# A change to a kernel

A Trainium2 kernel in raw Bass. Each change is traced through the code before it is run; then its result is given, and at the end why.

## The inputs

From the reference program:

~~~python
D_MODEL = 1024
BATCH = 1
SEQ = 512
DEPTH = 1
DEC_BATCH = 8
DEC_SEQ = 1
PAST_LEN = 4096
PAGE_SIZE = 128
MLSTM_HEADS = 4
MLSTM_WIDTH = D_MODEL
MLSTM_HEAD_DIM = MLSTM_WIDTH // MLSTM_HEADS
CHUNK = 128
S5_WIDTH = D_MODEL // 2
S5_GROUP = 16
S5_GROUPS = S5_WIDTH // S5_GROUP
S5_STATE = 64
D_FF = -(-(8 * D_MODEL) // (3 * 256)) * 256
P_TOTAL = 4 * MLSTM_WIDTH + 2 * MLSTM_HEADS + S5_WIDTH + 2 * D_MODEL
EPS = 1e-6
kernel_name = "mlstm_s5_gated_hybrid_step"
~~~

The reference program's inputs, by name, type and shape:

~~~text
x_prompt: float32 [1, 512, 1024]
x_sample: float32 [8, 1, 1024]
state_mlstm_C: float32 [1, 8, 4, 256, 256]
state_mlstm_n: float32 [1, 8, 4, 256]
state_mlstm_m: float32 [1, 8, 4]
state_s5_re: float32 [1, 8, 32, 64]
state_s5_im: float32 [1, 8, 32, 64]
norm_mix_g: float32 [1, 1024]
w_in: float32 [1, 1024, 6664]
b_in: float32 [1, 6664]
mlstm_norm_g: float32 [1, 1024]
w_a: float32 [1, 1024, 1024]
s5_A_re: float32 [1, 32, 64]
s5_A_im: float32 [1, 32, 64]
s5_log_dt: float32 [1, 32]
s5_B_re: float32 [1, 32, 64, 16]
s5_B_im: float32 [1, 32, 64, 16]
s5_C_re: float32 [1, 32, 16, 64]
s5_C_im: float32 [1, 32, 16, 64]
s5_D: float32 [1, 512]
w_glu: float32 [1, 512, 512]
b_glu: float32 [1, 512]
w_b: float32 [1, 512, 1024]
w_out: float32 [1, 1024, 1024]
norm_ffn_g: float32 [1, 1024]
w_ff1: float32 [1, 1024, 2816]
w_ff3: float32 [1, 1024, 2816]
w_ff2: float32 [1, 2816, 1024]
norm_final_g: float32 [1024]
~~~

## The kernel

This version passes the check below. Parts that the changes do not touch are left out, as marked.

~~~python
from contextlib import ExitStack
import concourse.bass as bass
from concourse import mybir
F32 = mybir.dt.float32
F32R = mybir.dt.float32r
ALU = mybir.AluOpType
ACT = mybir.ActivationFunctionType
P = 128
D = 1024
KC = D // P
SEQ, NS = 512, 8
T = SEQ + NS
HALVES = ((0, 256), (256, 264))
H, DH = 4, 256
NE = DH // P
SC = SEQ // P
F_TILES = 22
L = 8
NB = SEQ // L
LEVELS = 6
PAIRS = 4
NCOL = 1 + NB + NS
U = 1024
RING = 3
# ... lines 25 to 72 left out
class At:
    def __init__(self, static, coef=0, i=None):
        self.static, self.coef, self.i = static, coef, i
    def plus(self, k):
        return At(self.static + k, self.coef, self.i)
    def val(self, scale=1, add=0):
        v = self.static * scale + add
        return v if self.i is None else self.coef * scale * self.i + v
    def slot(self):
        return self.static % RING
    def visits(self):
        return At(self.static // RING, self.coef // RING, self.i)
# ... lines 85 to 97 left out
    def do(self, ins):
        self.add(ins)
        self.settle()
def build(nc, wst, xt, small, apar, vbias, c0, y_o, cp_o, mp_o, s5p_o, cs_o, ns_o, ms_o, s5s_o):
# ... lines 102 to 105 left out
    with ctx:
# ... lines 107 to 119 left out
        raw = [sb(f"raw{s}", [P, U]) for s in range(RING)]
        WH = [sb(f"w_high{s}", [P, U], F32R) for s in range(RING)]
        WL = [sb(f"w_low{s}", [P, U], F32R) for s in range(RING)]
        ones = sb("ones", [P, P])
# ... lines 124 to 132 left out
        HH = sb("h_high", [P, KC, T], F32R)
        at_hl = cursor[0]
        HL = sb("h_low", [P, KC, T], F32R)
        x_sq = sb("x_sq", [P, KC, T], at=at_hl)
# ... lines 137 to 183 left out
        UQ = sb("u_by_step", [P, PAIRS, 2, NB + NS])
# ... lines 185 to 209 left out
        X = sb("x_tokens", [P, KC, T], at=at_cs)
# ... lines 211 to 213 left out
        gate_w = sb("gate_weights", [P, KC, 64], at=at_kt + 2112 * 2)
# ... lines 215 to 217 left out
        tp = [sb(f"s5_setup{k}", [P, 272], at=at_os + 3328 + 1088 * k) for k in range(7)]
# ... lines 219 to 274 left out
        G = ctx.enter_context(nc.psum_tensor("G", [P, 4, 512], F32))
        Q = ctx.enter_context(nc.psum_tensor("Q", [P, 4, 512], F32))
        A, B = 0, 2
# ... lines 278 to 283 left out
        x_in = [sem(f"x_in{k}") for k in range(4)]
        gb_in, par_in, sm_in = sem("gb_in"), sem("par_in"), sem("sm_in")
        w_in = [sem(f"w_in{s}") for s in range(RING)]
        w_hi, w_lo = sem("w_hi"), sem("w_lo")
        unit_done = sem("unit_done")
        sq_ready, sq_added, sq_summed, uq_clear, uq_used, packed = sem("sq_ready"), sem("sq_added"), sem("sq_summed"), sem("uq_clear"), sem("uq_used"), sem("packed")
# ... lines 290 to 292 left out
        xg_ready, hh_ready, hl_ready = sem("xg_ready"), sem("hh_ready"), sem("hl_ready")
        consts, rows_in, flog, gates_ready = sem("consts"), sem("rows_in"), sem("flog"), sem("gates_ready")
        r24_raw, r24_ready, cols_done = sem("r24_raw"), sem("r24_ready"), sem("cols_done")
        s5_dt, s5_arg, s5_ang, s5_trig = sem("s5_dt"), sem("s5_arg"), sem("s5_ang"), sem("s5_trig")
# ... lines 297 to 371 left out
        def tokens_in(i):
            return slice(P * i, P * i + P) if i < SC else slice(T - P, T)
# ... lines 374 to 382 left out
        def _(sp):
            for k in range(4):
                sp.dma_start(X[:, 2 * k:2 * k + 2, :], xt[:, 2 * k:2 * k + 2, :]).then_inc(x_in[k], 16)
            def load(n, unit=None):
                unit = n.val() if unit is None else unit
                sp.dma_start(raw[n.slot()][:], wst[bass.ds(unit, 1)].rearrange("a p n -> (a p) n")).then_inc(w_in[n.slot()], 16)
# ... lines 389 to 391 left out
            with sp.Fori(1, FIRST_FILL // RING) as i:
                for s in range(RING):
                    sp.wait_ge(w_lo, RING * i + s - RING + 1)
                    load(At(s, RING, i))
            for n in range(FIRST_FILL // RING * RING, AFTER_FILL):
                sp.wait_ge(w_lo, n - RING + 1)
                load(At(n), FILL[n - FIRST_FILL] if n >= FIRST_FILL else n)
            with sp.Fori(AFTER_FILL // RING, (N_FF - 4) // RING) as i:
                for s in range(RING):
                    sp.wait_ge(w_lo, RING * i + s - RING + 1)
# ... lines 402 to 411 left out
            sp.wait_ge(w_lo, n - RING + 1)
            load(At(n))
            sp.wait_ge(unit_done, N_OUT)
            load_a21(0)
            for n in range(N_FF - 3, N_FF):
                sp.wait_ge(w_lo, n - RING + 1)
                load(At(n))
            sp.wait_ge(w_lo, N_FF - 2)
            load_a11(0)
            load_a21(1)
            sp.wait_ge(w_lo, N_FF - 1)
            load_a12(0)
            sp.wait_ge(w_lo, N_FF)
            load_a22(0)
            for r in range(1, NR):
# ... lines 427 to 429 left out
                sp.wait_ge(w_lo, before + 5)
                load_a11(r)
                sp.wait_ge(w_lo, before + 6)
                if r + 1 < NR:
                    load_a21(r + 1)
                sp.wait_ge(w_lo, before + 7)
                load_a22(r)
            for count, (half, m) in enumerate(scale_order):
                sp.wait_ge(y_dve, count + 1)
                sp.dma_start(y_o[:, m, (H0, H1)[half]], X1[:, m, (H0, H1)[half]]).then_inc(y_out, 16)
        @block.scalar
        def _(act):
            def copy(out, in_, **kw):
                return act.activation(out, in_, ACT.Copy, **kw)
            def high(n):
                act.wait_ge(w_in[n.slot()], n.visits().val(16, 16))
                copy(WH[n.slot()][:], raw[n.slot()][:]).then_inc(w_hi, 1)
            def after(n):
                act.wait_ge(unit_done, n.val(1, 1))
                high(n.plus(RING))
# ... lines 450 to 474 stand in the diff
            act.activation(tp[5][:], tp[3][:], ACT.Sin, bias=half_pi[:, 0:1], scale=-1.0).then_inc(s5_trig, 1)
            after(At(1))
            act.wait_ge(hp_ready, 1)
            ub = YS[:, 0, 0:SEQ].rearrange("p (t b) -> p b t", t=L)
            for half in range(2):
                act.activation(ub[:, 32 * half:32 * half + 32, :], G[:, B + half, 0:256].rearrange("p (b t) -> p b t", t=L),
                               ACT.Identity, bias=par_of(0, "bias")[:, 0:1])
            act.activation(YS[:, 0, SEQ:T], G[:, B + 1, 256:264], ACT.Identity, bias=par_of(0, "bias")[:, 0:1]).then_inc(u_ready, 1)
            after(At(2))
            act.wait_ge(rows_in, 1)
            act.activation(gt[2][:], gt[2][:], ACT.Exp, scale=-1.0).then_inc(flog, 1)
            act.wait_ge(flog, 1)
            act.activation(gt[2][:], gt[2][:], ACT.Ln, bias=1.0).then_inc(flog, 1)
            def take_q(e):
                lo, hi = (G[:, B, 0:256], G[:, B + 1, 0:264]) if e == 0 else (Q[:, 0, 0:256], Q[:, 1, 0:264])
                bias = par_of(0, "bias")[:, 3 + e:4 + e]
                act.wait_ge(unit_done, N_MIX + 4 + e)
# ... lines 492 to 494 left out
            def first_uq(jj):
                ut, r = YS[:, 0, 0:SEQ].rearrange("p (h q b) -> p h q b", h=2, q=4), slice(32 * jj, 32 * jj + 32)
                for q in range(4):
                    copy(UQ[32 * q:32 * q + 32, jj, :, 0:NB], ut[r, :, q, :])
                return copy(UQ[96:128, jj, 1, NB:NB + NS], YS[r, 0, SEQ:T])
# ... lines 500 to 509 left out
            def gate(g, m):
                act.wait_ge(unit_done, gate_at(g, m) + 1)
# ... lines 512 to 516 left out
                high(At(gate_at(g, m) + RING))
            def glu(m):
# ... lines 519 to 522 left out
                pair = A if m % 2 == 0 else B
                act.activation(sg[:, m, 0:256], G[:, pair, 0:256], ACT.Sigmoid, bias=b_glu[:, m:m + 1])
                act.activation(sg[:, m, 256:T], G[:, pair + 1, 0:264], ACT.Sigmoid, bias=b_glu[:, m:m + 1]).then_inc(y2_raw, 1)
            def take_v(h, e):
                if e == 0:
                    act.wait_ge(v0_done, h + 1)
                else:
                    act.wait_ge(unit_done, N_MIX + PER_HEAD * h + 7)
# ... lines 531 to 533 left out
                pair = A if e == 0 else B
# ... lines 535 to 539 left out
            def body(h):
                n = At(N_MIX + PER_HEAD * h)
                def spread(q):
                    for jj in range(PAIRS):
                        for g in range(2):
                            last = copy(spread_rows(jj, q)[:, :, g, :], step_rows(jj, q),
                                        scale=parity[32 * jj:32 * jj + 32, g:g + 1])
                    return last
                def pad_ca():
                    act.wait_ge(ca_built, h + 1)
                    for g in range(2):
                        r = slice(64 * g, 64 * g + 64)
                        last = copy(CA[r].rearrange("p k c (j g n) -> p (k c) j g n", j=PAIRS, g=2)[:, :, :, g, :],
                                    CAP[r].rearrange("p k c (j n) -> p (k c) j n", j=PAIRS))
                    last.then_inc(ca_ready, 1)
                def scale_cs():
                    act.wait_ge(c_in, 16 * h + 16)
                    for b in range(NS):
                        last = copy(CS[:, b, :, :], CS[:, b, :, :], scale=par_of(h, "samp")[:, b:b + 1])
# ... lines 559 to 572 left out
                if h == 0:
                    act.activation(hpv("ecol"), hpv("ecol"), ACT.Exp, scale=-1.0).then_inc(ecol_ready, 1)
# ... lines 575 to 601 left out
                act.wait_ge(unit_done, n.val(1, 8))
                act.activation(oS[:, 0, 0:256], G[:, B, 0:256], ACT.Sigmoid, bias=par_of(h, "bias")[:, 5:6])
                act.activation(oS[:, 0, 256:T], G[:, B + 1, 0:264], ACT.Sigmoid, bias=par_of(h, "bias")[:, 5:6]).then_inc(o_ready, 1)
# ... lines 605 to 622 left out
                act.wait_ge(unit_done, n.val(1, 9))
                act.activation(oS[:, 1, 0:256], G[:, A, 0:256], ACT.Sigmoid, bias=par_of(h, "bias")[:, 6:7])
                act.activation(oS[:, 1, 256:T], G[:, A + 1, 0:264], ACT.Sigmoid, bias=par_of(h, "bias")[:, 6:7]).then_inc(o_ready, 1)
# ... lines 626 to 660 left out
                copy(emt[:], Q[:, 2, :]).then_inc(r_ready, 1)
# ... lines 662 to 666 left out
                act.activation(HQ, HO[:, :, SEQ:T], ACT.Square).then_inc(hq_ready, 1)
                if h < H - 1:
                    after(n.plus(12))
                else:
                    gelu(h - 1)
                    for m in range(4):
# ... lines 673 to 675 left out
                        copy(YH[:, m, :], YS[:, m, :]).then_inc(yh_ready, 1)
# ... lines 677 to 680 left out
                elif h >= 1:
# ... lines 682 to 687 left out
            act.activation(r24[:], r24[:], ACT.Exp).then_inc(r24_ready, 1)
# ... lines 689 to 697 left out
            for e in range(NE):
                copy(HAH[:, KC - NE + e, :], HO[:, e, :]).then_inc(hah_ready, 1)
            act.wait_ge(ha_in, 16)
            def heads_high(ks):
                for k in ks:
                    copy(HAH[:, k, :], HAf[:, k, :]).then_inc(hah_ready, 1)
            def y2_high(m):
                act.wait_ge(y2_ready, m + 1)
                copy(Y2H[:, m, 0:SEQ].rearrange("p (b t) -> p b t", t=L),
                     sg[:, m, 0:SEQ].rearrange("p (t b) -> p b t", t=L))
                copy(Y2H[:, m, SEQ:T], sg[:, m, SEQ:T]).then_inc(y2h_ready, 1)
# ... lines 709 to 719 left out
            for m in range(KC):
# ... lines 721 to 727 left out
                copy(MH[:, m, :], t3[:]).then_inc(mh_ready, 1)
            def split_high(q):
# ... lines 730 to 736 left out
                elif i == 5:
                    act.wait_ge(s4_ready, r + 1)
                elif i == 1:
                    act.wait_ge(a11_in, 16 * r + 16)
                elif i == 2:
                    act.wait_ge(a12_in, 16 * r + 16)
                elif i == 4:
                    act.wait_ge(s3_in, 16 * r + 16)
                else:
                    act.wait_ge(a22_in, 16 * r + 16)
                copy(halves_of(WH[w_at(q)], r), halves_of(round_source(r, i), r)).then_inc(w_hi, 1)
# ... lines 748 to 754 stand in the diff
                act.wait_ge(unit_done, n + 1)
                if n + RING < N_FF:
                    high(At(n + RING))
                for q in ((0, 1), (2,))[m - 5] if m in (5, 6) else ():
# ... lines 759 to 765 left out
                if m < 4:
                    copy(BH[:, 0, m, :], XS[:, m, H0])
                    act.wait_ge(t_ready, m + 1)
                    copy(BH[:, 2, m, :], part[:, 0, :]).then_inc(hh_ready, 1)
                else:
                    copy(BH[:, 6::-5, m - 4, :], XS[:, m, :].rearrange("p (a n) -> p a n", a=2)).then_inc(hh_ready, 1)
                    act.wait_ge(t_ready, m + 1)
                    copy(BH[:, 3:6, m - 4, :], part[:, 1:4, :]).then_inc(hh_ready, 1)
            split_high(3)
            square_of(LAST)
            def up_round(r):
                u, x, k = up_index(r), bank_x(r), hid_at(r)
                def take(i, bank, slot, s, sign=1.0):
                    for su, (t, o) in enumerate(((G, P51[:, slot - 1, :] if slot in (1, 2) else DT[:, slot, :]), (Q, CB[:, min(slot, 3), :]))):
                        act.wait_ge(su_done, 2 * (UNITS_R * r + i) + su + 1)
                        copy(o, t[:, bank, 0:HALF], scale=sign).then_inc(s, 1)
                def next_high(i):
                    if UNITS_R * r + i + 4 < UNITS_R * NR:
                        split_high(UNITS_R * r + i + 4)
# ... lines 785 to 792 stand in the diff
                    act.wait_ge(sq_summed, 2)
                    act.activation(frq[:, 1, :], G[:, 3, 0:HALF], ACT.Sqrt, bias=eps[:, 0:1], scale=1.0 / D)
                    act.activation(frq[:, 0, :], Q[:, 3, 0:HALF], ACT.Sqrt, bias=eps[:, 0:1], scale=1.0 / D).then_inc(root_ready, 1)
                take(3, x, 0, took_x3)
                next_high(3)
# ... lines 798 to 800 left out
                next_high(4)
                if r == 0:
                    act.activation(junk_a[:, 2:3], eps[:], ACT.Silu)
                next_high(5)
# ... lines 805 to 808 left out
                if right_behind(r + 1):
                    hidden_high(u, k)
                    next_high(6)
                else:
                    next_high(6)
                    if not splits_late(r):
                        hidden_high(u, k)
            def hidden_high(u, k):
                act.wait_ge(hid_ready, 2 * u + 1)
                copy(HIDH[:, 0:5, k, :], DT[:, 1:6, :]).then_inc(hidh_ready, 1)
                act.wait_ge(hid_ready, 2 * u + 2)
                copy(HIDH[:, 5:7, k, :], DT[:, 6:8, :]).then_inc(hidh_ready, 1)
            def down_round(r):
                for i in range(UNITS_R):
                    if UNITS_R * r + i + 4 < UNITS_R * NR:
                        split_high(UNITS_R * r + i + 4)
                    if r == NR - 2 and i >= 5:
                        for m in (0, 1) if i == 5 else (4, 5):
                            act.wait_ge((took_z5, took_x6)[m // 4], 2 * r + m % 4 + 1)
                            act.activation(sqf[m % 4 + m // 4 * 2][:], X1[:, m, :], ACT.Square).then_inc(sq_ready, 1)
# ... lines 829 to 832 left out
            def scale_by_gain(m, part):
                copy(X1[:, m, part], X1[:, m, part], scale=g_fin[:, m:m + 1]).then_inc(gained, 1)
            def final_part(r, i):
                if i == 2 or i == 4:
                    m0, part, s = (2, H0, took_y2) if i == 2 else (6, H1, took_x4)
                    for su in range(2):
                        act.wait_ge(s, 2 * r + su + 1)
                        act.activation(sqh[i - 2 + su][:], X1[:, m0 + su, part], ACT.Square).then_inc(sq_ready, 1)
                    if i == 4:
                        act.wait_ge(sq_ready, 2 * KC + 8)
                        for m in (6, 7):
                            scale_by_gain(m, H1)
                elif i == 3:
                    act.wait_ge(sq_ready, 2 * KC + 4)
# ... lines 847 to 849 left out
                    act.wait_ge(sq_ready, 2 * KC + 6)
                    for m in (2, 3):
                        scale_by_gain(m, H0)
                elif i == 5:
                    for su in range(2):
                        act.wait_ge(took_z5, 2 * r + su + 1)
                        act.activation(sqh[4 + su][:], X1[:, 2 + su, H1], ACT.Square).then_inc(sq_ready, 1)
                    root_of_half(1)
                    act.wait_ge(sq_ready, 2 * KC + 10)
                    for m in (2, 3):
                        scale_by_gain(m, H1)
                elif i == 6:
# ... lines 862 to 867 left out
            for r, (kind, _, _) in enumerate(ROUNDS):
                up_round(r) if kind == "up" else down_round(r)
            root_of_half(0)
            for count, (half, m) in enumerate(scale_order):
                act.wait_ge(y_dve, count + 1)
# ... lines 873 to 875 left out
        def _(pool):
# ... lines 877 to 906 left out
            tt(t[0], dt, ar, ALU.mult).then_inc(s5_arg, 1)
# ... lines 908 to 1113 left out
            def sum_11(r):
                pool.wait_ge(s_in[r % 2], 32 * (r // 2) + 16)
                pool.wait_ge(w_lo, N_FF + UNITS_R * r + 1)
                add_block(FB[r % 2], r, 0, 0, s_in[r % 2])
            def sum_first(r):
                pool.wait_ge(a11_in, 16 * r + 16)
                pool.wait_ge(w_lo, N_FF + UNITS_R * r + 2)
# ... lines 1121 to 1135 left out
        def _(dve):
            own = Order(dve, dve_own)
            tt, ts, stt = dve.tensor_tensor, dve.tensor_scalar, dve.scalar_tensor_tensor
            def low(n):
                dve.wait_ge(w_hi, n.val(1, 1))
                tt(WL[n.slot()][:], raw[n.slot()][:], WH[n.slot()][:].bitcast(F32), ALU.subtract).then_inc(w_lo, 1)
            def done(n):
                dve.wait_ge(unit_done, n.val(1, 1))
# ... lines 1144 to 1147 left out
            def take_u(h):
# ... lines 1149 to 1151 left out
                for half in range(2):
                    own.add(ts(ub[:, 32 * half:32 * half + 32, :], G[:, B + half, 0:256].rearrange("p (b t) -> p b t", t=L),
                               par_of(h, "bias")[:, 0:1], None, ALU.add))
                ts(YS[:, h, SEQ:T], G[:, B + 1, 256:264], par_of(h, "bias")[:, 0:1], None, ALU.add).then_inc(u_ready, 1)
                low(n.plus(RING))
            def k_or_q(h, j):
                n = At(N_MIX + PER_HEAD * h)
                dst, e, pair, ready = ((kT, 0, A, k0_ready), (kT, 1, B, k1_ready), (qT, 0, A, q0_ready), (qT, 1, B, q1_ready))[j]
# ... lines 1160 to 1164 left out
                for half, (c, w) in enumerate(HALVES):
# ... lines 1166 to 1170 left out
                low(n.plus(1 + j + RING))
            own.add(dve.memset(ones[:], 1.0))
            dve.memset(half_pi[:], 1.5707963267948966)
            dve.memset(eps[:], EPS).then_inc(consts, 1)
            dve.memset(UQ[:], 0.0).then_inc(uq_clear, 1)
            def tsc(o, a, s1, op1, s2=None, op2=ALU.bypass):
                own.do(ts(o, a, s1, s2, op1, op2) if s2 is not None else ts(o, a, s1, None, op1))
            ai, dt = par[:, 1, :], par[:, 2, :]
# ... lines 1179 to 1192 stand in the diff
            dve.wait_ge(s5_dt, 1)
            own.do(tt(t[1], dt, ai, ALU.mult))
            tsc(t[4], t[1], 0.15915494309189535, ALU.mult)
            tsc(t[4], t[4], ROUND, ALU.add)
            ts(t[4], t[4], -ROUND, None, ALU.add).then_inc(s5_turns, 1)
            dve.wait_ge(root_ready, 1)
            dve.reciprocal(rx[:, 0:SC + 1], rx[:, 0:SC + 1]).then_inc(inverse_ready, 1)
            dve.wait_ge(w_hi, 1)
            credit(w_lo)
# ... lines 1202 to 1217 stand in the diff
            dve.wait_ge(s5_trig, 3)
            own.do(tt(re1, t[0], t[5], ALU.mult))
            own.do(tt(im1, t[0], t[4], ALU.mult))
            def square(ore, oim, re, im, w):
# ... lines 1222 to 1230 left out
            low(At(RING))
            low(At(N_MIX + RING))
            dve.wait_ge(s5_den, 1)
            dve.reciprocal(tp[2][:], tp[2][:]).then_inc(s5_rden, 1)
# ... lines 1235 to 1239 left out
            for half, (c0_, w) in enumerate(HALVES):
                r = 64 * half
                own.add(ts(ig[:, c0_:c0_ + w], G[r:r + 4, A + half, 0:w], bg[r:r + 4, 0:1], None, ALU.add))
                own.add(ts(fg[:, c0_:c0_ + w], G[r + 32:r + 36, A + half, 0:w], bg[r + 32:r + 36, 1:2], None, ALU.add))
# ... lines 1244 to 1248 left out
            low(At(N_MIX + 3 + RING))
# ... lines 1250 to 1264 left out
            low(At(N_MIX + 4 + RING))
            own.settle()
            dve.wait_ge(cols_done, 1)
            own.add(dve.tensor_copy(hpv("ecol").rearrange("p h j -> p j h"), Q[:, 3, 32:32 + SC * H].rearrange("p (j h) -> p j h", h=H)))
            own.add(dve.tensor_copy(hpv("acol").rearrange("p h j -> p j h"), Q[:, 3, 0:SC * H].rearrange("p (j h) -> p j h", h=H)))
# ... lines 1270 to 1276 left out
            fre, fim = (bcast(x[:, 256:272], 2, [P, 16, 32]) for x in (tp[6], tp[2]))
# ... lines 1278 to 1286 left out
            def body(h):
# ... lines 1288 to 1295 left out
                if h >= 1:
                    low(n.plus(5 + RING))
                    low(n.plus(6 + RING))
# ... lines 1299 to 1472 left out
            low(At(gate_at(1, 1) + RING))
# ... lines 1474 to 1485 left out
            def filled_glu(pair):
                done(At(AT_GLU + pair))
                low(At(AT_GLU + pair + RING))
# ... lines 1489 to 1497 left out
            low(At(gate_at(0, 2) + RING))
# ... lines 1499 to 1509 left out
            low(At(gate_at(1, 2) + RING))
            for m in range(KC):
                for g in range(2):
                    t, pair = gate_tile(g, m), mix_pair(g, m)
                    if m >= 3:
                        done(At(gate_at(g, m)))
                        low(At(gate_at(g, m) + RING))
# ... lines 1517 to 1520 left out
                    low(At(mix_at(g, m) + RING))
# ... lines 1522 to 1529 left out
            def sum_12(r):
                dve.wait_ge(w_lo, N_FF + UNITS_R * r + 4)
# ... lines 1532 to 1538 left out
                else:
                    own.do(tt(part[:, 1, :], XS[:, m, H1], XS[:, m - 4, H1], ALU.subtract))
                    own.do(stt(part[:, 2, :], part[:, 1, :], -1.0, XS[:, m - 4, H0], ALU.mult, ALU.subtract))
                    stt(part[:, 3, :], part[:, 2, :], -1.0, XS[:, m, H0], ALU.mult, ALU.subtract).then_inc(t_ready, 1)
# ... lines 1543 to 1549 stand in the diff
                dve.wait_ge(w_hi, N_FF + q + 1)
                tt(halves_of(WL[w_at(q)], r), halves_of(round_source(r, i), r), halves_of(WH[w_at(q)], r).bitcast(F32),
                   ALU.subtract).then_inc(w_lo, 1)
            for m in range(KC):
# ... lines 1554 to 1556 left out
                src = [(G if bank < 4 else Q)[:, (bank + h) % 4, 0:w] for h, (_, w) in enumerate(HALVES)]
# ... lines 1558 to 1564 left out
                if n + RING < N_FF:
                    low(At(n + RING))
# ... lines 1567 to 1571 left out
                if m < 4:
                    dve.wait_ge(hh_ready, KC + m + 1)
                    tt(BL[:, 0, m, :], XS[:, m, H0], BH[:, 0, m, :].bitcast(F32), ALU.subtract)
                    tt(BL[:, 2, m, :], part[:, 0, :], BH[:, 2, m, :].bitcast(F32), ALU.subtract).then_inc(hl_ready, 1)
                else:
                    k = m - 4
                    dve.wait_ge(hh_ready, KC + 4 + 2 * k + 1)
                    tt(BL[:, 6::-5, k, :], XS[:, m, :].rearrange("p (a n) -> p a n", a=2), BH[:, 6::-5, k, :].bitcast(F32),
                       ALU.subtract).then_inc(hl_ready, 1)
                    dve.wait_ge(hh_ready, KC + 4 + 2 * k + 2)
                    tt(BL[:, 3:6, k, :], part[:, 1:4, :], BH[:, 3:6, k, :].bitcast(F32), ALU.subtract).then_inc(hl_ready, 1)
# ... lines 1583 to 1592 left out
            def up_round(r):
# ... lines 1594 to 1597 left out
                for su, t in enumerate((G, Q)):
# ... lines 1599 to 1613 left out
                for su, (p5, u3) in enumerate(((P51[:, 1, :], DT[:, 7, :]), (CB[:, 2, :], CB[:, 3, :]))):
# ... lines 1615 to 1618 left out
                for su, t in enumerate((G, Q)):
# ... lines 1620 to 1654 left out
            def down_round(r):
                x, p = bank_x(r), hid_at(r)
                last = r == NR - 1
                def take(i, bank, row, half, s, after=None, then=None):
                    for su, t in enumerate((G, Q)):
# ... lines 1660 to 1672 left out
                    elif last and i < 5:
                        for su in range(2):
                            add_half_square(2 * i - 6 + su, (H0, H1)[i - 3])
                    elif last and i == 5:
# ... lines 1677 to 1695 left out
                take(5, 2, 0, H1, took_z5, took_x3)
                take(6, x, 1, H0, took_x6)
                if r >= 2 and splits_late(r - 2):
                    hidden_low(up_index(r - 2), hid_at(r - 2))
# ... lines 1700 to 1713 stand in the diff
                dve.wait_ge(root_ready, 2 + 2 - half)
                columns = rt[:, 3 * half:3 * half + 3]
                dve.reciprocal(columns, columns).then_inc(inverse_ready, 1)
            def scale_out(count):
                half, m = scale_order[count]
# ... lines 1719 to 1722 left out
            for r, (kind, _, _) in enumerate(ROUNDS):
# ... lines 1724 to 1727 left out
            for count in range(2, 8):
                scale_out(count)
        @block.tensor
        def _(pe):
            mm = pe.matmul
            def tiles(pair):
                t = G if pair < 4 else Q
                return [t[:, pair % 4, 0:256], t[:, pair % 4 + 1, 0:264]]
            def product(slot, hi, lo, out, cols, start=True, stop=True, ready=None, past=0, w0=0):
                n = len(cols)
                for x, k in enumerate(cols):
# ... lines 1739 to 1741 left out
                    for t, (w, h) in enumerate(((WH, hi), (WH, lo), (WL, hi))):
                        for o, (c0_, width) in zip(out, HALVES):
                            last = mm(o, w[slot][:, c], h[:, k, c0_:c0_ + width],
                                      start=start and x == 0 and t == 0, stop=stop and x == n - 1 and t == 2)
                return last
            def unit(n, hi, lo, pair, cols=range(KC), **kw):
                pe.wait_ge(w_lo, n.val(1, 1))
# ... lines 1749 to 1763 stand in the diff
                part = ident_early[:] if i < SC else ident_early[:, P - NS:P]
# ... lines 1765 to 1771 stand in the diff
                    pe.wait_ge(w_hi, 1)
                for half, (c0_, w) in enumerate(HALVES):
                    for g in range(2):
                        r = 32 * (2 * half + g)
                        last = mm(G[r:r + 32, A + half, 0:w], gate_w[:, k, 32 * g:32 * g + 32], xg[k][:, c0_:c0_ + w],
# ... lines 1777 to 1798 stand in the diff
            pe.wait_ge(k0_ready, 1)
            unit(At(N_MIX + 4), HH, HL, 4)
            def gate_columns():
                pe.wait_ge(r24_raw, 1)
                for j in range(SC):
# ... lines 1804 to 1806 left out
                for h in range(H):
                    last = mm(Q[:, 3, 64 + 24 * h:64 + 24 * h + 24], sel[:, h, :], r24[:], start=True, stop=True)
                last.then_inc(cols_done, 1)
            def glu(m):
                n = At(AT_GLU + m // 2)
                pe.wait_ge(w_lo, n.val(1, 1))
# ... lines 1813 to 1817 left out
                product(n.slot(), YH, YL, tiles(A if m % 2 == 0 else B), range(4), w0=4 * (m % 2)).then_inc(
                    glu_sig if m % 2 == 0 else unit_done, 1)
            def v_unit(n, e):
                for k in range(KC):
                    sl = n.plus(5 + k // 4).slot()
                    wc = slice(256 * (k % 4) + P * e, 256 * (k % 4) + P * e + P)
                    for t, (w, h) in enumerate(((WH, HH), (WH, HL), (WL, HH))):
                        for o, (c0_, width) in zip(tiles(A if e == 0 else B), HALVES):
                            last = mm(o, w[sl][:, wc], h[:, k, c0_:c0_ + width], start=k == 0 and t == 0, stop=k == KC - 1 and t == 2)
                return last
            def turn_v(h):
                pe.wait_ge(v0_ready, h + 1)
                pe.wait_ge(v1_ready, h + 1)
                for i in range(SC):
                    for e in range(NE):
                        at = 256 * (i % 2) + P * e
                        pe.transpose(G[:, A + i // 2, at:at + P], vT[:, e, P * i:P * i + P], ident)
# ... lines 1835 to 1841 left out
            def conv(h):
                pe.wait_ge(conv_used, h + 1)
                for t in range(L):
                    for half in range(1 + t // 4):
                        for jj in range(PAIRS):
                            last = mm(Q[32 * jj:32 * jj + 32, 3, NB * t:NB * t + NB], KZ[:, jj, t - 4 * half, :],
                                      UQ[:, jj, half, 0:NB], start=t == 0, stop=False, skip_group_check=True)
                last.then_inc(uq_used, 1)
            def y_scan(h):
                pe.wait_ge(scanned, h + 1)
                for t in range(L):
                    for c in range(2):
                        for jj in range(PAIRS):
                            last = mm(Q[32 * jj:32 * jj + 32, 3, NB * t:NB * t + NB], CA[:, t + 1, c, 32 * jj:32 * jj + 32],
                                      S[:, c, jj, 0:NB], start=False, stop=t == L - 1 and c == 1, skip_group_check=True)
                last.then_inc(y_done, 1)
            def body(h):
                n = At(N_MIX + PER_HEAD * h)
                pe.wait_ge(w_lo, n.val(1, 7))
# ... lines 1861 to 1866 left out
                v_unit(n, 1).then_inc(unit_done, 2)
# ... lines 1868 to 1875 left out
                for j in range(SC):
                    q_bank, q_off = (j, 0) if j < 2 else (2, 256 * (j - 2))
                    for e in range(NE):
                        last = mm(Q[:, q_bank, q_off:q_off + SEQ - P * j], kT[:, e, P * j:P * j + P], qT[:, e, P * j:SEQ],
# ... lines 1880 to 1882 left out
                unit(n.plus(7), HH, HL, B)
# ... lines 1884 to 1997 left out
            for m in range(KC):
# ... lines 1999 to 2010 left out
                if m >= 3:
                    pe.wait_ge(gate_ready, 2 * m + 1)
                    unit(At(gate_at(1, m)), HH, HL, B)
                    pe.wait_ge(mix_used, 2 * m + 1)
                elif m == 0:
# ... lines 2016 to 2019 left out
                unit(At(mix_at(1, m)), HAH, HAL, A)
            pe.wait_ge(gate_ready, 2 * KC)
            for m in range(KC):
                if m == 0:
                    unit(At(N_OUT), MH, ML, B, ready=ml_ready)
# ... lines 2025 to 2029 left out
            def part_product(r, i, su, ks, start, stop, ready=None, at=None):
# ... lines 2031 to 2034 left out
                for k in ks:
# ... lines 2036 to 2038 left out
                    for t, (w, h) in enumerate(((WH, hi), (WH, lo), (WL, hi))):
                        last = mm((G, Q)[su][:, bank, 0:HALF], w[s][:, c], h[:, RHS[i], k, :],
                                  start=start and i < 3 and k == ks[0] and t == 0, stop=stop and k == ks[-1] and t == 2,
                                  skip_group_check=True)
                return last
            def bank_free(r, i, su):
# ... lines 2045 to 2047 left out
                elif i == 1:
# ... lines 2049 to 2052 left out
                elif i == 2:
# ... lines 2054 to 2057 left out
            def round_of(r):
# ... lines 2059 to 2062 left out
                for i in range(UNITS_R):
                    pe.wait_ge(w_lo, N_FF + UNITS_R * r + i + 1)
# ... lines 2065 to 2075 left out
                    if r == 0:
                        if i == 0:
                            pe.wait_ge(x1_ready, KC - 1)
                            pe.wait_ge(hl_ready, KC + 4)
                        elif i == 1:
                            pe.wait_ge(x1_ready, KC)
                    for su in range(2):
                        bank_free(r, i, su)
                        if r == 0 and i in (2, 3) and su == 0:
                            last = part_product(r, i, su, ks, True, True, hl_ready, lambda k: KC + 4 + 2 * k + (1 if i == 2 else 2))
                        elif r == NR - 1 and i == 6 and su == 1:
                            part_product(r, i, su, ks[:1], True, False)
                            sum_squares(1, False)
                            last = part_product(r, i, su, ks[1:], False, True)
                        else:
# ... lines 2091 to 2097 stand in the diff
                if late:
                    pe.wait_ge(x2_late, 2)
# ... lines 2100 to 2106 stand in the diff
                    last = mm((Q, G)[half][r0:P, 1, j:j + 1], src[:, base + r0:base + P], ones[:, 0:1],
                              start=not late and j == 0, stop=late or half == 1, skip_group_check=True)
                if late or half == 1:
                    last.then_inc(sq_summed, 1)
            def spread_inverse(half):
                pe.wait_ge(ident_made, 2)
                pe.wait_ge(inverse_ready, 3 + 2 - half)
                for j, (_, w) in enumerate(FIN_TILES):
                    last = mm((Q, G)[half][:, 3, P * j:P * j + w], rt[:, 3 * half + j:3 * half + j + 1].broadcast_to([P, P]),
# ... lines 2116 to 2123 left out
def kernel(**inputs):
# ... lines 2125 to 2131 left out
    w_in, b_in = a["w_in"][0], a["b_in"][0]
# ... lines 2133 to 2140 left out
    gates[:, :, 0:H] = chunks(w_in, np.arange(OFF_G, OFF_G + H))
    gates[:, :, 32:32 + H] = chunks(w_in, np.arange(OFF_G + H, OFF_G + 2 * H))
    for h in range(H):
        n = N_MIX + PER_HEAD * h
        wst[n] = chunks(w_in, tile(OFF_U, h)).reshape(P, U)
        for e in range(NE):
            wst[n + 1 + e] = chunks(w_in, tile(D, NE * h + e)).reshape(P, U)
            wst[n + 3 + e] = chunks(w_in, tile(0, NE * h + e)).reshape(P, U)
            wst[n + 7 + e] = chunks(w_in, tile(3 * D, NE * h + e)).reshape(P, U)
        v = chunks(w_in, np.arange(2 * D + DH * h, 2 * D + DH * h + DH))
# ... lines 2151 to 2154 left out
    for m in range(KC):
        n = N_MERGE + PER_MERGE * m
        wst[n] = chunks(w_in, tile(OFF_GB, m)).reshape(P, U)
        wst[n + 1][:, 0:512] = chunks(w_b, tile(0, m)).reshape(P, 512)
        wst[n + 2] = chunks(w_in, tile(OFF_GA, m)).reshape(P, U)
# ... lines 2160 to 2238 left out
~~~

## The check

Each version is built for the chip and then run in the instruction-level simulator with its race detector on. The run must end, and the outputs must be finite and agree with the reference within bounds. A version can fail by a data race, a semaphore race, a deadlock, NaN or inf, wrong values, a read of memory that it has not written, or a refusal by the build. The simulator fills memory that was never written with NaN and refuses most reads of bytes that still belong to an earlier tile.

## Change 1, to the kernel above

~~~diff
--- before.py
+++ after.py
@@ -450,25 +450,27 @@
             def gate_cols(ap):
                 return ap.rearrange("p (k c) -> p k c", c=P)[:, :, 0:64]
             act.dma_start(gb[:], small[:, NSM:NSM + 44]).then_inc(gb_in, 16)
-            for k in range(KC):
-                act.wait_ge(x_in[k // 2], 16)
-                act.activation(x_sq[:, k, :], X[:, k, :], ACT.Square).then_inc(sq_ready, 1)
+            for p in range(KC // 2):
+                act.wait_ge(x_in[p], 16)
+                act.activation(x_sq[:, 2 * p:2 * p + 2, :], X[:, 2 * p:2 * p + 2, :], ACT.Square).then_inc(sq_ready, 2)
             act.wait_ge(par_in, 16)
             act.activation(par[:, 2, :], par[:, 2, :], ACT.Exp).then_inc(s5_dt, 1)
-            act.wait_ge(s5_arg, 1)
-            act.activation(tp[0][:], tp[0][:], ACT.Exp).then_inc(s5_trig, 1)
             act.wait_ge(consts, 1)
             act.activation(junk_a[:, 0:1], eps[:], ACT.Sqrt)
-            act.wait_ge(w_in[0], 16)
-            copy(gate_w[:], gate_cols(raw[0][:])).then_inc(w_hi, 1)
             act.wait_ge(sq_summed, 1)
             act.activation(rx[:, 0:SC + 1], G[:, B + 1, 0:SC + 1], ACT.Sqrt, bias=eps[:, 0:1], scale=1.0 / D).then_inc(root_ready, 1)
             act.dma_start(sm[:], small[:, 0:NSM]).then_inc(sm_in, 16)
+            act.wait_ge(w_in[0], 16)
+            copy(gate_w[:], gate_cols(raw[0][:])).then_inc(w_hi, 1)
             high(At(1))
-            high(At(2))
             for k in range(KC):
                 act.wait_ge(xg_ready, k + 1)
                 copy(HH[:, k, :], xg[k][:]).then_inc(hh_ready, 1)
+                if k == 0:
+                    high(At(2))
+                elif k == 4:
+                    act.wait_ge(s5_arg, 1)
+                    act.activation(tp[0][:], tp[0][:], ACT.Exp).then_inc(s5_trig, 1)
             high(At(RING))
             act.wait_ge(s5_ang, 1)
             act.activation(tp[4][:], tp[1][:], ACT.Sin).then_inc(s5_trig, 1)
@@ -748,7 +750,7 @@
             def square_of(m):
                 act.wait_ge(x1_ready, m + 1)
                 if m >= 2:
-                    act.wait_ge(sq_added, 1 + m - 1)
+                    act.wait_ge(sq_added, KC // 2 + m - 1)
                 act.activation(fsq[m % 2][:], X1[:, m, :], ACT.Square).then_inc(sq_ready, 1)
             for m in range(KC):
                 n = N_OUT + m
@@ -785,8 +787,8 @@
                 if u > 0:
                     act.wait_ge(hid_ready, 2 * u - 1)
                 take(0, 2, 2, took_z0)
+                next_high(0)
                 take(1, x, 1, took_x1)
-                next_high(0)
                 next_high(1)
                 next_high(2)
                 if r == 0:
@@ -1179,14 +1181,7 @@
             t = [x[:] for x in tp]
             def add_squares(p):
                 dve.wait_ge(sq_ready, 2 * p + 2)
-                last = tt(x_sq[:, 2 * p, :], x_sq[:, 2 * p, :], x_sq[:, 2 * p + 1, :], ALU.add)
-                if p > 0:
-                    own.do(last)
-                    last = tt(x_sq[:, 0, :], x_sq[:, 0, :], x_sq[:, 2 * p, :], ALU.add)
-                if p < 3:
-                    own.do(last)
-                else:
-                    last.then_inc(sq_added, 1)
+                tt(x_sq[:, 2 * p, :], x_sq[:, 2 * p, :], x_sq[:, 2 * p + 1, :], ALU.add).then_inc(sq_added, 1)
             ROUND = 1.5 * 2 ** 23
             for p in range(4):
                 add_squares(p)
@@ -1202,16 +1197,15 @@
             def h_low(k):
                 dve.wait_ge(hh_ready, k + 1)
                 tt(HL[:, k, :], xg[k][:], HH[:, k, :].bitcast(F32), ALU.subtract).then_inc(hl_ready, 1)
-            low(At(1))
             dve.wait_ge(gb_in, 16)
             dve.wait_ge(inverse_spread, 1)
             for k in range(KC):
                 stt(xg[k][:], X[:, k, :], g_mix[:, k:k + 1], rx_all, ALU.mult, ALU.mult).then_inc(xg_ready, 1)
                 if k >= 1:
                     h_low(k - 1)
-                if k == 3:
-                    low(At(2))
             h_low(KC - 1)
+            low(At(1))
+            low(At(2))
             dve.wait_ge(sm_in, 16)
             dve.tensor_copy(hp[:, :, 0:10], smv("hp").rearrange("p (h c) -> p h c", h=H)).then_inc(hp_ready, 1)
             re1, im1 = a_pow[:, 0, 0, :], a_pow[:, 1, 0, :]
@@ -1543,7 +1537,7 @@
             def add_square(m):
                 dve.wait_ge(sq_ready, KC + m + 1)
                 if m >= 2:
-                    dve.wait_ge(sq_added, 1 + m)
+                    dve.wait_ge(sq_added, KC // 2 + m)
                 tt(facc[:], fsq[0][:] if m == 1 else facc[:], fsq[m % 2][:], ALU.add).then_inc(sq_added, 2 if m == 1 else 1)
             def split_low(q):
                 r, i = divmod(q, UNITS_R)
@@ -1700,14 +1694,14 @@
             def add_whole_square(i):
                 dve.wait_ge(sq_ready, 2 * KC + i + 1)
                 if i > 1:
-                    dve.wait_ge(sq_added, 1 + KC + i - 1)
+                    dve.wait_ge(sq_added, KC // 2 + KC + i - 1)
                 tt(facc[:], sqf[0][:] if i == 1 else facc[:], sqf[i][:], ALU.add).then_inc(sq_added, 1)
             def add_half_square(k, half):
                 if k < 6:
                     dve.wait_ge(sq_ready, 2 * KC + 4 + k + 1)
                 else:
                     dve.wait_ge(x2_late, 1)
-                dve.wait_ge(sq_added, 1 + KC + 3 + k)
+                dve.wait_ge(sq_added, KC // 2 + KC + 3 + k)
                 part = facc[:, half]
                 tt(part, part, sqh[k], ALU.add).then_inc(sq_added, 1)
             def invert(half):
@@ -1749,15 +1743,17 @@
                 last = product(n.slot(), hi, lo, tiles(pair), cols, **kw)
                 last.then_inc(unit_done, 1)
             pe.wait_ge(uq_clear, 1)
-            def keep_busy(count):
+            def keep_busy(count, w=512):
                 for x in range(count):
-                    mm(G[:, A, 0:512], ones[:], UQ[:].rearrange("p j h n -> p (j h n)")[:, 0:512], start=True, stop=True)
-            keep_busy(8)
-            pe.wait_ge(sq_added, 1)
-            for i in range(SC + 1):
-                last = mm(G[:, B + 1, i:i + 1], x_sq[:, 0, tokens_in(i)], ones[:, 0:1], start=i == 0, stop=True, skip_group_check=True)
+                    mm(G[:, A, 0:w], ones[:], UQ[:].rearrange("p j h n -> p (j h n)")[:, 0:w], start=True, stop=True)
+            keep_busy(4)
+            for p in range(KC // 2):
+                pe.wait_ge(sq_added, p + 1)
+                for i in range(SC + 1):
+                    last = mm(G[:, B + 1, i:i + 1], x_sq[:, 2 * p, tokens_in(i)], ones[:, 0:1], start=p == 0 and i == 0,
+                              stop=p == KC // 2 - 1, skip_group_check=True)
             last.then_inc(sq_summed, 1)
-            keep_busy(1)
+            keep_busy(2, P)
             pe.wait_ge(ident_made, 1)
             pe.wait_ge(inverse_ready, 1)
             for i in range(SC + 1):
@@ -1765,7 +1761,7 @@
                 last = mm(Q[:, 2 + i // SC, P * (i % SC):P * (i % SC) + part.shape[1]], rx[:, i:i + 1].broadcast_to([P, P]), part,
                           start=True, stop=True)
             last.then_inc(inverse_spread, 1)
-            keep_busy(2)
+            keep_busy(1)
             for k in range(KC):
                 pe.wait_ge(xg_ready, k + 1)
                 if k == 0:
@@ -1777,22 +1773,21 @@
                                   start=k == 0, stop=k == KC - 1, skip_group_check=True)
                 if k == KC - 1:
                     last.then_inc(unit_done, 1)
-                pe.wait_ge(hl_ready, k + 1)
-                for u, out, terms in ((1, tiles(B), ((WH, HH), (WH, HL), (WL, HH))), (2, tiles(4), ((WH, HH), (WH, HL)))):
+                pe.wait_ge(hh_ready, k + 1)
+                for u, out in ((1, tiles(B)), (2, tiles(4))):
                     if k == 0:
                         pe.wait_ge(w_hi, u + 1)
-                        if u == 1:
-                            pe.wait_ge(w_lo, u + 1)
-                    for t, (wt, h) in enumerate(terms):
+                    for t, h in enumerate((HH, HL)):
+                        if u == 1 and t == 1:
+                            pe.wait_ge(hl_ready, k + 1)
                         for o, (c0_, w) in zip(out, HALVES):
-                            last = mm(o, wt[u][:, P * k:P * k + P], h[:, k, c0_:c0_ + w], start=k == 0 and t == 0, stop=u == 1 and k == KC - 1 and t == 2)
-                    if u == 1 and k == KC - 1:
-                        last.then_inc(unit_done, 1)
-            pe.wait_ge(w_lo, 3)
-            for k in range(KC):
-                for o, (c0_, w) in zip(tiles(4), HALVES):
-                    last = mm(o, WL[2][:, P * k:P * k + P], HH[:, k, c0_:c0_ + w], start=False, stop=k == KC - 1)
-            last.then_inc(unit_done, 1)
+                            mm(o, WH[u][:, P * k:P * k + P], h[:, k, c0_:c0_ + w], start=k == 0 and t == 0, stop=False)
+            for u, out in ((1, tiles(B)), (2, tiles(4))):
+                pe.wait_ge(w_lo, u + 1)
+                for k in range(KC):
+                    for o, (c0_, w) in zip(out, HALVES):
+                        last = mm(o, WL[u][:, P * k:P * k + P], HH[:, k, c0_:c0_ + w], start=False, stop=k == KC - 1)
+                last.then_inc(unit_done, 1)
             unit(At(N_MIX + 2), HH, HL, 6)
             pe.wait_ge(u_ready, 1)
             unit(At(N_MIX + 3), HH, HL, B)
@@ -2091,7 +2086,7 @@
                             last = part_product(r, i, su, ks, True, True)
                         last.then_inc(su_done, 1)
                     if r == 0 and i == 2:
-                        pe.wait_ge(sq_added, 1 + KC)
+                        pe.wait_ge(sq_added, KC // 2 + KC)
                         mm(G[:, 3, 0:HALF], ones[:], facc[:, H0], start=True, stop=True)
                         mm(Q[:, 3, 0:HALF], ones[:], facc[:, H1], start=True, stop=True).then_inc(sq_summed, 1)
             def sum_squares(half, late):
@@ -2100,7 +2095,7 @@
                     src = sqh[7]
                 else:
                     pe.wait_ge(took_y2, 2 * NR)
-                    pe.wait_ge(sq_added, 1 + KC + 10 - half)
+                    pe.wait_ge(sq_added, KC // 2 + KC + 10 - half)
                     src = facc[:, (H0, H1)[half]]
                 for j, (base, _) in enumerate(FIN_TILES):
                     r0 = 96 if late and j == 2 else 0
~~~

### Trace

1. Hunks in the diff's order.
- ACT prologue: squares go two planes per instruction. The `tp[0]` Exp, the `gate_w` copy and `high(At(2))` move. Touches x_sq, tp[0], gate_w, WH[2], sq_ready, s5_trig, w_hi.
- `square_of`, `add_square`, `add_whole_square`, `add_half_square` and two PE waits: the base of sq_added goes from 1 to `KC // 2` = 4.
- `up_round`: `next_high(0)` moves ahead of `take(1, ...)`.
- `add_squares`: one add per pair, sq_added +1 each.
- DVE: `low(At(1))` and `low(At(2))` move behind `h_low(KC - 1)`.
- PE prologue: filler counts and width change, and the sum over pairs moves into PSUM G bank 3.
- PE units 1 and 2: unit 1's WL term leaves the k loop; the waits on hh_ready, hl_ready and w_lo move.

2. Squares. For p=0, `act.wait_ge(x_in[p], 16)` covers X planes 0 and 1, because SP's load k=0 writes `2 * k:2 * k + 2`. p=3 covers planes 6 and 7. Each instruction adds 2 to sq_ready: 2, 4, 6, 8. DVE waits `2 * p + 2` = 2, 4, 6, 8. The total stays 8, so the later `KC + m + 1` keeps its meaning. The operand is [128, 2, 520] fp32 in SBUF on both sides, which is legal for ScalarE.

3. Does dropping `own.do` leave a same-engine read after write? Add p reads planes 2p and 2p+1 and writes plane 2p; the next add touches 2p+2 and 2p+3. No add reads an earlier add's result any more, so no settle is needed there.

4. PSUM sum. PE waits sq_added p+1 and reads plane 2p. At p=0, i=0 the start clears the bits of bank 3 over all four quadrants, since M=128. Columns 1 to 4 then find clear bits and overwrite; at p=1..3 all five columns add. That is the rule the Trainium skill's PSUM page states for two groups in disjoint columns of one bank. The fifth slice is tokens 392 to 519, also 128 wide. `keep_busy` writes bank 0 only, and none of it falls inside the accumulation. The finished column is the sum of four pair sums, the same mathematical value as before.

5. x_sq lies at `at_hl`, over HL. Can h_low(0) overwrite a plane PE still reads? DVE passes `inverse_spread` only after PE's spread matmuls, which follow sq_summed, root_ready and inverse_ready. All four sq_added values were waited on by PE before that. The odd planes were read by adds whose completions lie in the same chain. Closed by `dve.wait_ge(inverse_spread, 1)`.

6. Filler: `UQ ... [:, 0:w]` with w=128 lies inside 576 columns, and the memset is waited on through uq_clear. The gate matmuls restart at k=0, so the filler's values do not enter their sums.

7. sq_added totals: prologue 4. add_square m=1 adds 2, giving 6; m=2 waits 4+2=6 and gives 7; m=7 waits 11 and gives 12. PE waits 4+8=12. square_of(2) waits 5, met only by the jump to 6, when fsq[0] has been read. square_of(3) waits 6, fsq[1] read by the same add. square_of(7) waits 10, reached after m=5, the last reader of fsq[1]. add_whole_square i=1..3 gives 13, 14, 15, with waits of 13 and 14 at i=2 and 3. add_half_square k=0 waits 4+8+3+0=15; k=5 waits 20. PE's `sum_squares` waits 22 or 21, one base shift of 3 from the old 19 or 18. All increments are DVE's. Whether another wait on sq_added stands in lines left out cannot be told.

8. ACT order. gate_w: ACT waits w_in[0] 16, copies, w_hi=1. DVE's `wait_ge(w_hi, 1)` before `credit(w_lo)` still guards raw[0]. PE waits w_hi 1 before the gate matmuls. ACT reaches the copy after sq_summed, which needs only squares, adds and PE, none of which needs w_hi. No cycle.

9. w_hi order is gate, high(1), high(2): 1, 2, 3. high(2) now follows HH plane 0. PE at k=0, u=1 waits 2; at u=2 waits 3. ACT needs xg_ready 1 for plane 0, which DVE gives before its h_low(0) wait. At k=1 DVE writes xg[1], then waits hh_ready 1. At k=4 ACT waits s5_arg, incremented by Pool's `tt(t[0], dt, ar, ...)`. The s5_dt it depends on is already posted by ACT. DVE's h_low(5) may stall on ACT here, yet the printed code makes nothing before s5_arg depend on it. Pool's waits between are left out.

10. s5_trig: Exp, Sin, Sin all come from ACT; DVE waits 3 after its moved lows. Both Sins precede `after(At(1))`, so the wait for 3 does not need unit_done. high(At(RING)) needs load 3, which SP issues after w_lo 1, the credit. Closed.

11. w_lo: credit 1, low(1) waits w_hi 2 and gives 2, low(2) waits w_hi 3 and gives 3. SP refills raw[1] only at w_lo 2 and raw[2] at 3, after both ACT's and DVE's reads. PE's tail waits `u + 1` = 2, then 3, before reading WL[1] and WL[2].

12. PE k loop. HH[k] is covered by `pe.wait_ge(hh_ready, k + 1)`. HL[k] at u=1, t=1 by hl_ready k+1; u=2, t=1 comes later on the same queue and is covered too. At k=7 PE waits hl_ready 8; DVE gets there without PE. Products per unit: WH·HH, WH·HL over k, then WL·HH over k, the same three as before.

13. Banks: unit 1 uses G 2 and 3, unit 2 uses Q 0 and 1, one group per bank, start only at k=0, t=0, stop at the last WL matmul. G bank 3 held the squares; ACT's Sqrt read it before root_ready, and PE passed inverse_ready. DVE reads rx_all while PE writes other banks; if rx_all is the spread's Q 2 and 3, they are rewritten by unit 3 only after hl_ready 8, which follows the last stt.

14. unit_done: gates 1, unit 1 gives 2 after its WL terms, unit 2 gives 3. ACT's `after(At(1))` waits 2 before high(4) overwrites WH[1]; DVE's low(4) waits w_hi 5, thus WL[1] is free. ACT reads G banks 2 and 3 after this wait, and PE's next B unit waits u_ready. Closed.

15. `next_high(0)` writes the half for q=7r+4. take(0) has waited su_done `2 * (7r) + 2`, so PE has finished unit 7r. The `+ 4` spacing suggests that unit held the slot, but `w_at` is left out. Can took_x1, now later, be needed for s3_in? The visible part of Pool's `sum_first` waits a11_in and w_lo N_FF+7r+2, one of the values unit 1 needs anyway. No cycle shows; the rest of the s3 path is left out.

16. Weighing: the riskiest access is h_low's write of HL over planes PE now reads in four rounds, closed by the inverse_spread wait. The second is the moved split in up_round, resting partly on unseen lines. Forecast: the version should run to the end with the same values.

Verdict before the run: it passes the check (chance of passing: 84 in 100).

### Result

The version passed the check. It also gave the right result on a Trainium2 chip.

## Why change 1 passed

A near version deadlocked:

~~~text
DeadlockException: Deadlock detected!
simulate(): machine quiescent with 5 timeline(s) still parked — deadlock:
  Core 0: DVE waits for ACT, ACT waits for DVE.
  The program has branches, so an instruction said to be still to come may never run.
  Core 0: DVE is stuck at I-3980 (EventSemaphore, just before kernel.py:1541): sq_ready (Sem113) is 6 and must be >= 10. ACT I-1314 (Activation, kernel.py:754) would add 1, but comes 1 instruction after I-1313, where ACT is stuck; 15 more instructions would add to it.
[cut]
~~~

From that version to this one (the hunks that bear on the fault; 4 others are left out):

~~~diff
--- before.py
+++ after.py
@@ -453,5 +453,5 @@
             for p in range(KC // 2):
                 act.wait_ge(x_in[p], 16)
-                act.activation(x_sq[:, 2 * p:2 * p + 2, :], X[:, 2 * p:2 * p + 2, :], ACT.Square).then_inc(sq_ready, 1)
+                act.activation(x_sq[:, 2 * p:2 * p + 2, :], X[:, 2 * p:2 * p + 2, :], ACT.Square).then_inc(sq_ready, 2)
             act.wait_ge(par_in, 16)
             act.activation(par[:, 2, :], par[:, 2, :], ACT.Exp).then_inc(s5_dt, 1)
@@ -751,5 +751,5 @@
                 act.wait_ge(x1_ready, m + 1)
                 if m >= 2:
-                    act.wait_ge(sq_added, 1 + m - 1)
+                    act.wait_ge(sq_added, KC // 2 + m - 1)
                 act.activation(fsq[m % 2][:], X1[:, m, :], ACT.Square).then_inc(sq_ready, 1)
             for m in range(KC):
@@ -1181,5 +1181,5 @@
             t = [x[:] for x in tp]
             def add_squares(p):
-                dve.wait_ge(sq_ready, p + 1)
+                dve.wait_ge(sq_ready, 2 * p + 2)
                 tt(x_sq[:, 2 * p, :], x_sq[:, 2 * p, :], x_sq[:, 2 * p + 1, :], ALU.add).then_inc(sq_added, 1)
             ROUND = 1.5 * 2 ** 23
@@ -1538,5 +1538,5 @@
                 dve.wait_ge(sq_ready, KC + m + 1)
                 if m >= 2:
-                    dve.wait_ge(sq_added, 1 + m)
+                    dve.wait_ge(sq_added, KC // 2 + m)
                 tt(facc[:], fsq[0][:] if m == 1 else facc[:], fsq[m % 2][:], ALU.add).then_inc(sq_added, 2 if m == 1 else 1)
             def split_low(q):
~~~

The change replaces eight squaring instructions by four, while later waits still count from eight: `dve.wait_ge(sq_ready, KC + m + 1)`. What keeps that right is `.then_inc(sq_ready, 2)`: four instructions give 8, squares of m = 0 and 1 give 10, and `add_square(1)` waits for exactly 10. `add_squares` matches it with `2 * p + 2`, that is 2, 4, 6, 8.

The near version added 1 per pair and waited `p + 1`. Its prologue was consistent but ended at 4; two squares later sq_ready was 6, the message's "is 6 and must be >= 10", just before the add in `add_square`. ACT, one instruction before its next square, waited for DVE. In that version the sq_added wait for m = 2 was `1 + m - 1` = 2, already met by the prologue's 4, so the likely blocker is `x1_ready`; its increment is left out.

The other counter also moved: the prologue now adds 4 to sq_added instead of 1, and the new waits use `KC // 2`. The near version's bases of 1 are met too early, so those waits no longer keep ACT from rewriting fsq before DVE's add has read it. Whether `x1_ready` alone would have kept that order cannot be told from the printed lines, and the deadlock came first.

The deciding rule, that a wait counts all earlier increments, comes from the code and the message.

The trace in hindsight. The forecast was right. Steps 2 and 7 decided it: sq_ready recounts to 2, 4, 6, 8, and sq_added to 4 after the prologue, 6 after m = 1 and 12 after m = 7, with PE waiting for 12, then 21 or 22. Step 16 ranked the HL overwrite first, while the near version broke at the count that step 2 had closed. Steps 7, 9, 13 and 15 left doubts on left-out lines: other sq_added waits, Pool's waits before s5_arg, where rx_all lies, and `w_at` with the s3 path. The pass settles these for the simulator; the right result on the chip agrees.

To carry over. When instructions that increment a semaphore are merged or split, recount its total at the end of that phase and check every later wait on the same semaphore, including those far away whose base constant assumes the old total.
